# A change to a kernel

A Trainium2 kernel in raw Bass. Each change is traced through the code before it is run; then its result is given, and at the end why.

## The inputs

From the reference program:

~~~python
D_MODEL = 1024
BATCH = 1
SEQ = 128
DEPTH = 1
DEC_BATCH = 1
DEC_SEQ = 256
PAST_LEN = 128
GRID_W = 64
N_HEADS = 8
Q_LORA = 512
KV_LORA = 256
QK_NOPE = 64
QK_ROPE = 32
V_HEAD = 64
QK_HEAD = QK_NOPE + QK_ROPE
ATTN_SCALE = QK_HEAD ** -0.5
ROPE_BASE = 10000.0
Q_BLOCK = 128
FN_GROUPS = 4
FN_GROUP_W = 128
FN_WIDTH = FN_GROUPS * FN_GROUP_W
N_GROUPS = 4
EXPERTS_PER_GROUP = 4
N_EXPERTS = N_GROUPS * EXPERTS_PER_GROUP
TOP_K_EXPERTS = 2
D_EXPERT = 512
EPS = 1e-6
IN_WIDTH = Q_LORA + KV_LORA + QK_ROPE + FN_WIDTH + 2 * D_MODEL
IN_OFFSETS = (Q_LORA, Q_LORA + KV_LORA, Q_LORA + KV_LORA + QK_ROPE, Q_LORA + KV_LORA + QK_ROPE + FN_WIDTH, Q_LORA + KV_LORA + QK_ROPE + FN_WIDTH + D_MODEL)
kernel_name = "hybrid_mla_fnet_hmoe_diffusion_step"
~~~

The reference program's inputs, by name, type and shape:

~~~text
x_prompt: float32 [1, 128, 1024]
x_sample: float32 [1, 256, 1024]
cache_ckv: float32 [1, 1, 128, 256]
cache_kpe: float32 [1, 1, 128, 32]
c: float32 [1, 1024]
c_ctx: float32 [1024]
w_mod: float32 [1, 1024, 6144]
b_mod: float32 [1, 6144]
norm1_g: float32 [1, 1024]
w_in: float32 [1, 1024, 3360]
q_a_norm_g: float32 [1, 512]
w_q_b: float32 [1, 512, 768]
kv_a_norm_g: float32 [1, 256]
w_kv_b: float32 [1, 256, 1024]
q_norm_g: float32 [1, 96]
k_norm_g: float32 [1, 96]
w_attn_o: float32 [1, 512, 1024]
w_fnet: float32 [1, 512, 1024]
w_out: float32 [1, 1024, 1024]
norm2_g: float32 [1, 1024]
w_router_group: float32 [1, 1024, 4]
b_router_group: float32 [1, 4]
w_router_expert: float32 [1, 1024, 16]
b_router_expert: float32 [1, 16]
w_exp_gate: float32 [1, 16, 1024, 512]
w_exp_up: float32 [1, 16, 1024, 512]
w_exp_down: float32 [1, 16, 512, 1024]
~~~

## The kernel

This version passes the check below. Parts that the changes do not touch are left out, as marked.

~~~python
from contextlib import ExitStack
import numpy as np
import concourse.bass as bass
from concourse import mybir
F32 = mybir.dt.float32
I32 = mybir.dt.int32
ALU = mybir.AluOpType
ACT = mybir.ActivationFunctionType
AX = mybir.AxisListType
P = 128
D = 1024
KC = D // P
NT = 3
NTOK = NT * P
Q_LORA, KV_LORA, ROPE, NOPE, VH, H = 512, 256, 32, 64, 64, 8
QKH = NOPE + ROPE
FNW, FG = 512, 4
TOKW = Q_LORA + KV_LORA + ROPE + FNW
GATE0 = TOKW
GRID_W = 64
NG, EPG = 4, 4
NE = NG * EPG
DE = 512
EPS = 1e-6
SCALE = QKH ** -0.5
SLOTS = 64
MAX_TILES = NTOK // SLOTS
ALL_TILES = NE + 2 * NTOK // SLOTS
SLOT_ROWS = -(-(ALL_TILES + 1) * SLOTS // P) * P
CUT = 704
PIECE = 4096
TOKK = 5
RING1 = 4
ESLOTS = 3
C_ID, C_ONE, C_TRI, C_FS, C_SL, C_SC = 0, 128, 256, 384, 512, 1536
C_RC, C_RS, C_DESC, C_STEP, C_EARLIER = 1792, 1824, 1856, 1872, 1878
NCON = 2134
def constants():
    t = np.zeros((P, NCON), np.float64)
    i = np.arange(P)
    t[:, C_ID:C_ID + P] = np.eye(P)
    t[:, C_ONE:C_ONE + P] = 1.0
    t[:, C_TRI:C_TRI + P] = i[:, None] < i[None, :]
    t[:, C_STEP:C_STEP + 6] = np.array([-1] + [SLOTS * k for k in range(1, MAX_TILES)])[None, :]
    t[:, C_EARLIER:C_EARLIER + NE * NE] = np.tril(np.ones((NE, NE)), -1).reshape(1, -1)
    ang = 2 * np.pi * np.outer(i, i) / P
    t[:, C_FS:C_FS + P] = -np.sin(ang) / np.sqrt(P)
    s = 2 * P
    for ch in range(2):
        a = 2 * np.pi * (np.outer(i + ch * P, np.arange(s)) % s) / s
        t[:, C_SL + ch * 512:C_SL + ch * 512 + 256] = np.cos(a) / np.sqrt(s)
        t[:, C_SL + ch * 512 + 256:C_SL + ch * 512 + 512] = np.sin(a) / np.sqrt(s)
    t[:, C_SC:C_SC + P] = np.cos(ang) / np.sqrt(P)
    t[:, C_SC + P:C_SC + 2 * P] = np.sin(ang) / np.sqrt(P)
    freqs = np.float32(10000.0) ** (-np.arange(8, dtype=np.float32) / np.float32(8))
    for tt in range(2):
        pos = i + tt * P
        for ax, q in enumerate((pos // GRID_W, pos % GRID_W)):
            a = (q.astype(np.float32)[:, None] * freqs[None, :]).astype(np.float32).astype(np.float64)
            t[:, C_RC + tt * 16 + ax * 8:C_RC + tt * 16 + ax * 8 + 8] = np.cos(a)
            t[:, C_RS + tt * 16 + ax * 8:C_RS + tt * 16 + ax * 8 + 8] = np.sin(a)
    t[:, C_DESC:C_DESC + 16] = np.tile(np.arange(4, 0, -1), 4)[None, :]
    return t.astype(np.float32)
class Steps:
    def __init__(self, sem, names):
        self.sem, self.names, self.count = sem, names, 0
        self.value = {n: i + 1 for i, n in enumerate(names)}
        assert len(self.value) == len(names)
    def at(self, name):
        return self.sem, self.value[name]
    def mark(self, name):
        assert self.names[self.count] == name, (name, self.names[self.count])
        self.count += 1
        return self.sem, 1
PARTS = {"g": 2, "mod": 4}
FILL = [("g", 13), ("g", 14), ("g", 15), ("mod", 1, 0), ("mod", 1, 1), ("g", 12), ("g", 8), ("mod", 1, 2), ("g", 9), ("mod", 1, 3),
        ("g", 10), ("g", 11), ("g", 4), ("mod", 2, 0), ("g", 5), ("mod", 2, 1), ("g", 6), ("g", 7),
        ("g", 0), ("mod", 2, 2), ("g", 1), ("mod", 2, 3), ("g", 2), ("g", 3)]
FILL = [x for f in FILL for x in ([(f[0], f[1], 0), (f[0], f[1], 1)] if len(f) == 2 else [f])]
EARLY_BANK = {13: 5, 14: 6, 15: 0}
EARLY = 6
UNITS = [(h, t) for h in range(H) for t in range(NT)]
AT = [[FILL[n] for n in range(EARLY, len(FILL)) if (n - EARLY) * len(UNITS) // (len(FILL) - EARLY) == u] for u in range(len(UNITS))]
def ends(u):
    return [(k, c) for k, c, part in AT[u] if part == PARTS[k] - 1]
MIDDLE = [("tok", 0), ("T", "c"), ("tok", 1), ("T", 0), ("tok", 2), ("G", 13), ("KV", "c"), ("T", 1), ("G", 14), ("FA", 0), ("FA", 1),
          ("KV", 0), ("XK", "c"), ("QB", 0), ("T", 2), ("FA", 2), ("XK", 0), ("KV", 1), ("FA", 3), ("XQ", 0),
          ("QB", 1), ("XK", 1), ("KV", 2), ("FB", 0), ("XQ", 1), ("QB", 2), ("XK", 2), ("FB", 1), ("G", 15), ("XQ", 2)]
ROW = {"c": 3, 0: 0, 1: 1, 2: 2}
KSLOT = {"c": 0, 1: 1, 2: 2, 0: 3}
DVE_MIDDLE = [("tok", 0), ("T", "c"), ("tok", 1), ("T", 0), ("tok", 2), ("kh", "c"), ("T", 1), ("kn", "c"),
              ("kh", 0), ("kn", 0), ("T", 2), ("qn", 0), ("kh", 1), ("kn", 1), ("qn", 1), ("kh", 2), ("kn", 2), ("qn", 2)]
ACT_MIDDLE = [("tok", 0), ("tok", 1), ("tok", 2), ("vv", "c"), ("rk", "c"), ("ge", 13), ("ge", 14), ("fA", 0), ("fA", 1), ("vv", 0), ("rk", 0),
# ... lines 94 to 146 left out
def program(nc, a):
    ctx = ExitStack()
    with ctx:
        def sb(name, shape, dt=F32):
            return ctx.enter_context(nc.sbuf_tensor(name, shape, dt))
        def sem(name):
            return ctx.enter_context(nc.semaphore(name))
        con = sb("con", [P, NCON])
        x_sb = sb("x_sb", [P, NT, D])
        hT = sb("hT", [P, KC, NTOK])
        work = sb("work", [P, 5632])
        yTt = sb("yTt", [P, 1536])
        big = sb("big", [P, 9 * PIECE])
        small = sb("small", [P, 726])
        tab = sb("tab", [1, 67], I32)
        sidx = sb("sidx", [P, 6], I32)
        ident, ones = con[:, C_ID:C_ID + P], con[:, C_ONE:C_ONE + P]
        tri, steps6 = con[:, C_TRI:C_TRI + P], con[:, C_STEP:C_STEP + 6]
        earlier = con[:, C_EARLIER:C_EARLIER + NE * NE].rearrange("p (n k) -> p n k", n=NE)
        dft_c, dft_s = con[:, C_SC:C_SC + P], con[:, C_FS:C_FS + P]
        def piece(n):
            return big[:, n * PIECE:(n + 1) * PIECE]
        wqb = x_sb[:, :, :].rearrange("p a b -> p (a b)").rearrange("p (k n) -> p k n", k=4)
        vv = work[:, 0:2048].rearrange("p (s n) -> p s n", s=4)
        qaT = work[:, 2048:3584].rearrange("p (k n) -> p k n", k=4)
        ckvT = work[:, 3584:4608].rearrange("p (k r n) -> p k r n", k=2, r=4)
        ckv = work[:, 4608:5632].rearrange("p (r n) -> p r n", r=4)
        wf_a, wf_b = x_sb[:, :, :], work[:, 2048:3072]
        yT = yTt[:, :].rearrange("p (g n) -> p g n", g=4)
        misc = piece(4)
        wkvb = misc[:, 0:2048].rearrange("p (k n) -> p k n", k=2)
# ... lines 178 to 202 left out
        junk = big[:, A0 + 11424:A0 + 12448]
        g5 = piece(5)[:, 0:2048].rearrange("p (r n) -> p r n", r=2)
        wr = big[:, A0 + 11264:A0 + 11424].rearrange("p (k n) -> p k n", k=KC)
        h2T = big[:, A0 + 13312:A0 + 16384].rearrange("p (k n) -> p k n", k=KC)
        h2 = hT[:, :, :].rearrange("p a b -> p (a b)").rearrange("p (t n) -> p t n", t=NT)
        ybuf = big[:, 3 * PIECE:3 * PIECE + 6144].rearrange("p (t c n) -> p t c n", t=NT, c=2)
        xg = work[:, 0:3072].rearrange("p (s j n) -> p s j n", s=ESLOTS, j=2)
        xeT = work[:, 3072:3584].rearrange("p (i g s) -> p i g s", i=4, g=2)
        eg = work[:, 3584:3840]
        actv = work[:, 3840:4096]
        actT = work[:, 4096:4352].rearrange("p (j g s) -> p j g s", j=2, g=2)
        ye = hT[:, :, :].rearrange("p a b -> p (a b)").rearrange("p (s n) -> p s n", n=512)
        off = [0]
        def take(n):
            v = small[:, off[0]:off[0] + n]
            off[0] += n
            return v
        kvg, qng, kng, rb = take(256), take(96), take(96), take(20)
        g1T, qgT, shT, a1T = take(8), take(4), take(16), take(16)
# ... lines 222 to 226 left out
        fsl = take(6).rearrange("p (t c) -> p t c", t=NT)
# ... lines 228 to 231 left out
        ro = [4352]
        def rtake(n, pat=None, **kw):
            v = work[:, ro[0]:ro[0] + n]
            ro[0] += n
            return v.rearrange(pat, **kw) if pat else v
# ... lines 237 to 241 left out
        MM = MMf[:, 0:48].rearrange("p (t n) -> p t n", t=NT)
# ... lines 243 to 245 left out
        over = rtake(NE * 6, "p (e k) -> p e k", e=NE)
        before = rtake(NE * NE, "p (e k) -> p e k", e=NE)
        assert ro[0] <= 5632 - 99
        nt3, cum = rtake(48, "p (v n) -> p v n", v=3), rtake(51, "p (v n) -> p v n", v=3)
        B = [ctx.enter_context(nc.psum_tensor(f"bank{i}", [P, 512], F32)) for i in range(8)]
        modd = nc.dram_tensor("mod_rows", (2, 4096), F32, kind="Internal").ap()
        slots = nc.dram_tensor("slots", (SLOT_ROWS, D), F32, kind="Internal").ap()
        pe_done, v_done, a_done = sem("pe_done"), sem("dve_done"), sem("act_done")
        PE = Steps(pe_done, pe_steps())
        V = Steps(v_done, dve_order())
        A = Steps(a_done, act_order())
        zero_done = sem("zero_done")
        d_vec, d_con, d_con2, d_fnet, d_small, d_cache, d_kvb, d_qb, d_bmod = map(sem, ("d_vec", "d_con", "d_con2", "d_fnet", "d_small", "d_cache", "d_kvb", "d_qb", "d_bmod"))
        d_x = [sem(f"d_x{t}") for t in range(NT)]
        d_xre, d_mod1, d_mod2, d_bc, d_g5, d_out, d_outc = map(sem, ("d_xre", "d_mod1", "d_mod2", "d_bc", "d_g5", "d_out", "d_outc"))
        d_tokw = [sem(f"d_tokw{q}") for q in range(2)]
        d_ring = [sem(f"d_ring{i}") for i in range(RING1)]
        d_gu = [sem(f"d_gu{s}") for s in range(ESLOTS)]
        d_dn = [sem(f"d_dn{s}") for s in range(ESLOTS)]
        d_scat, d_xmore, d_ymore = map(sem, ("d_scatter", "d_xg_more", "d_y_more"))
        d_xg = [sem(f"d_xg{s}") for s in range(ESLOTS)]
        d_y0 = [sem(f"d_y_slot{s}") for s in range(ESLOTS)]
        d_gath = [sem(f"d_gather{t}") for t in range(NT)]
        all_stored = sem("all_stored")
        t_g, t_u, t_xeTp, t_xeTs = map(sem, ("t_gate", "t_up", "t_xeT_psum", "t_xeT_sbuf"))
        t_exp, t_act, t_aTp, t_aTs, t_y, t_ye = map(sem, ("t_exp", "t_act", "t_actT_psum", "t_actT_sbuf", "t_down", "t_y_sbuf"))
        fin, fin_pool, weighted, summed, gated = map(sem, ("y_ready", "y_ready_pool", "y_weighted", "y_summed", "y_gated"))
        tokw0 = big[:, A0 + 6144:A0 + 6144 + TOKK * TOKW].rearrange("p (k n) -> p k n", k=TOKK)
        win = a["w_in"][0].rearrange("(k p) n -> p k n", p=P)
        wmod = a["w_mod"][0].rearrange("(k p) n -> p k n", p=P)
        ring, n = {}, 0
        order = [("mod0", q) for q in range(4)] + [("tokw", 1), ("gate", 0), ("mod1", 0), ("mod1", 1), ("gate", 1), ("mod1", 2),
                                                   ("mod1", 3), ("gate", 2), ("mod2", 0), ("mod2", 1), ("gate", 3), ("mod2", 2),
# ... lines 279 to 281 left out
        def arrived(eng, key):
            s, k = ring[key]
            eng.wait_ge(d_ring[s], 16 * k)
        def rpiece(key, width):
            s = ring[key][0]
            return big[:, s * PIECE:s * PIECE + (PIECE // width) * width].rearrange("p (k n) -> p k n", n=width)
        used = {("mod0", q): "mod0" for q in range(4)}
        used[("tokw", 1)] = "tok 2"
        GCH = {0: [12, 13, 14, 15], 1: [8, 9, 10, 11], 2: [4, 5, 6, 7], 3: [0, 1, 2, 3]}
# ... lines 291 to 297 left out
        def routed(eng, e):
            return (eng.value_load(tab[0:1, bass.ds(16 + e, 1)], min_val=0, max_val=ALL_TILES),
                    eng.value_load(tab[0:1, bass.ds(e, 1)], min_val=1, max_val=MAX_TILES))
        block = ctx.enter_context(nc.Block())
        @block.sync
        def _(sp):
# ... lines 304 to 306 left out
            sp.dma_start(vrow[24:28, :], a["q_a_norm_g"].rearrange("b (k n) -> (b k) n", n=P)).then_inc(d_vec, 16)
            sp.dma_start(con[:, 0:128], a["const_table"][:, 0:128]).then_inc(d_con, 16)
            sp.dma_start(x_sb[:, 0, :], a["x_prompt"][0]).then_inc(d_x[0], 16)
            for q in range(4):
# ... lines 311 to 324 left out
            def load(key):
# ... lines 326 to 341 left out
                else:
                    dst, src = rpiece(key, D), a["w_attn_o"][0].rearrange("(k p) n -> p k n", p=P)
                sp.dma_start(dst, src).then_inc(d_ring[s], 16)
            wg = a["w_exp_gate"][0].rearrange("e (k p) n -> p e k n", p=P)
            wu = a["w_exp_up"][0].rearrange("e (k p) n -> p e k n", p=P)
            wd = a["w_exp_down"][0].rearrange("e (k p) n -> p e k n", p=P)
            def load_gate(e, s):
                sp.dma_start(piece(3 * s).rearrange("p (k n) -> p k n", n=DE), wg[:, e]).then_inc(d_gu[s], 16)
            def load_up(e, s):
                sp.dma_start(piece(3 * s + 1).rearrange("p (k n) -> p k n", n=DE), wu[:, e]).then_inc(d_gu[s], 16)
            def load_down(e, s):
                sp.dma_start(piece(3 * s + 2).rearrange("p (k n) -> p k n", n=D), wd[:, e]).then_inc(d_dn[s], 16)
# ... lines 354 to 356 left out
            load(("gate", 0))
            sp.dma_start(con[:, 128:NCON], a["const_table"][:, 128:NCON]).then_inc(d_con2, 16)
            sp.wait_ge(*PE.at("xT2"))
            sp.dma_start(wqb, a["w_q_b"][0].rearrange("(k p) n -> p k n", p=P)).then_inc(d_qb, 16)
# ... lines 361 to 395 left out
            sp.dma_start(wr[:, :, 0:NG], a["w_router_group"][0].rearrange("(k p) n -> p k n", p=P)).then_inc(d_bc, 16)
            sp.dma_start(wr[:, :, NG:NG + NE], a["w_router_expert"][0].rearrange("(k p) n -> p k n", p=P)).then_inc(d_bc, 16)
            load_up(0, 0)
            load_up(1, 1)
            sp.wait_ge(*PE.at("out 2 1"))
            load_down(0, 0)
            load_gate(1, 1)
            sp.wait_ge(*V.at("h2 2 1"))
            load_down(1, 1)
            load_gate(2, 2)
            def rows(t):
                t = nc.s_assert_within(t, 0, ALL_TILES - 1, skip_runtime_bounds_check_because=
                                       "16 experts' counts, 768 in all, are at most 28 tiles")
                return sp.snap(t * SLOTS)
            def load_tile(row, s, j, done):
                for g in range(2):
                    sp.dma_start(xg[SLOTS * g:SLOTS * (g + 1), s, j, :], slots[bass.ds(row, SLOTS), g * 512:(g + 1) * 512]).then_inc(done, 16)
            def load_rows(row, first, tiles, s):
                load_tile(row, s, 0, d_xg[s])
                with sp.If(tiles > 1):
                    load_tile(rows(first + 1), s, 1, d_xg[s])
                with sp.If(tiles < 2):
                    for g in range(2):
                        sp.dma_start(xg[g:g + 1, s, 1, :], a["const_table"][0:1, 0:512]).then_inc(d_xg[s], 16)
            sp.wait_ge(d_scat, 6 * 16)
            sp.wait_ge(*V.at("tab"))
            for s in range(ESLOTS):
                first, tiles = routed(sp, s)
                load_rows(rows(first), first, tiles, s)
            sp.wait_ge(*PE.at("router"))
            load_up(2, 2)
            load_down(2, 2)
            def store(T2, row, buf, done):
                sp.wait_ge(t_ye, T2)
                for g in range(2):
                    sp.dma_start(slots[bass.ds(row, SLOTS), g * 512:(g + 1) * 512], ye[SLOTS * g:SLOTS * (g + 1), buf, :]).then_inc(done, 16)
            def results(e, s, first, tiles):
                store(sp.snap(first + 2), rows(first), s, d_y0[s])
                with sp.If(tiles > 1):
                    store(sp.snap(first + 3), rows(first + 1), ESLOTS, d_ymore)
                    with sp.If(tiles > 2):
                        with sp.Fori(2, tiles) as j:
                            row = rows(first + j)
                            load_tile(row, s, 1, d_xmore)
                            store(sp.snap(first + j + 2), row, ESLOTS, d_ymore)
            def expert(e, s):
                first, tiles = routed(sp, e)
                next_first, next_tiles = routed(sp, e + ESLOTS)
                next_row, last = rows(next_first), sp.snap(first + tiles)
                def refill():
                    load_rows(next_row, next_first, next_tiles, s)
                    load_gate(e + ESLOTS, s)
                    load_up(e + ESLOTS, s)
                with sp.If(tiles < 3):
                    sp.wait_ge(t_u, last)
                    refill()
                results(e, s, first, tiles)
                with sp.If(tiles > 2):
                    refill()
                load_down(e + ESLOTS, s)
# ... lines 456 to 464 left out
            for t in range(NT):
                sp.wait_ge(fin, t + 1)
                sp.wait_ge(fin_pool, t + 1)
                dst = a["y_prompt"][0] if t == 0 else a["y_sample"][0, (t - 1) * P:t * P, :]
                sp.dma_start(dst, x_sb[:, t, :]).then_inc(d_out, 16)
            sp.wait_ge(d_out, 16 * NT)
            sp.wait_ge(d_outc, 32)
        @block.gpsimd
        def _(pool):
            nc.gpsimd.memset(c32, 0.0).then_inc(zero_done, 1)
            nc.gpsimd.memset(bmod, 0.0).then_inc(zero_done, 1)
            nc.gpsimd.memset(epsc, EPS).then_inc(zero_done, 1)
            nc.gpsimd.memset(yTt[:, 0:D], 0.0).then_inc(zero_done, 1)
            pool.wait_ge(*V.at("slots"))
            for s in range(ESLOTS):
                pool.wait_ge(d_y0[s], 16)
            pool.wait_ge(d_ymore, 16)
            for t in range(NT):
                for c in range(2):
                    nc.gpsimd.indirect_dma_start(slots, bass.IndirectOffsetOnAxis(ap=sidx[:, 2 * t + c:2 * t + c + 1], axis=0),
                                                 h2[:, t, :], None).then_inc(d_scat, 16)
            pool.wait_ge(all_stored, 1)
            for t in range(NT):
                for c in range(2):
# ... lines 489 to 498 left out
        def _(pe):
# ... lines 500 to 510 left out
            def modulation(j, bank, quarters=range(4)):
                for q in quarters:
                    arrived(pe, (f"mod{j}", q))
                    for k in (2 * q, 2 * q + 1):
                        for g in range(4):
                            i = mm(bank[32 * g:32 * g + 32, :], (c32_late if j else c32)[:, k, :],
                                   rpiece((f"mod{j}", q), 2048)[:, k % 2, 512 * g:512 * g + 512], start=(k == 0), stop=(k == KC - 1))
                return i
# ... lines 519 to 588 left out
            def heads_T(src, step):
                for h in range(H):
                    i = tr(B[5 + h // 4][0:QKH, (h % 4) * P:(h % 4 + 1) * P], src[:, h, :], ident)
                i.then_inc(*PE.mark(step))
            last_x = []
            def xk(r):
                pe.wait_ge(*V.at(f"kn {r}"))
                pe.wait_ge(*A.at(last_x[-1] if last_x else "fA 1"))
                heads_T(kh, f"XK {r}")
                last_x.append(f"kT {r}")
            def xq(t):
                pe.wait_ge(*V.at(f"qn {t}"))
                pe.wait_ge(*A.at(last_x[-1]))
                heads_T(qh, f"XQ {t}")
                last_x.append(f"qT {t}")
# ... lines 604 to 618 left out
            def fourier_ch(part):
                if part == 0:
                    pe.wait_ge(*A.at("fA 3"))
                    for pair in range(2):
                        b = (B[7], B[0])[pair]
                        mm(b[:, :], dft_c, fA[:, 2 * pair:2 * pair + 2, 0:256], start=True, stop=False)
                        i = mm(b[:, :], dft_s, fA[:, 2 * pair:2 * pair + 2, 256:512], start=False, stop=True)
                else:
                    pe.wait_ge(*A.at("yT 0"))
                    mm(B[7][:, :], dft_c, fA[:, :, 512:640], start=True, stop=False)
                    i = mm(B[7][:, :], dft_s, fA[:, :, 640:768], start=False, stop=True)
                i.then_inc(*PE.mark(f"FB {part}"))
            def scores(u):
                h, t = UNITS[u]
                if u >= 2:
                    pe.wait_ge(*A.at(f"p {u - 2}"))
                else:
                    pe.wait_ge(*A.at("qT 2"))
                k0, kn = (384, P) if t == 0 else (0, 384)
                mm(B[1 + u % 2][:, 0:kn], qT[0:QKH, h, t * P:(t + 1) * P], kT[0:QKH, h, k0:k0 + kn], start=True,
                   stop=True).then_inc(*PE.mark(f"S {u}"))
# ... lines 640 to 666 left out
            def probs_T(u):
                h, t = UNITS[u]
                pe.wait_ge(*V.at(f"pn {u}"))
                if u >= 2:
                    pe.wait_ge(*A.at(f"pT {u - 2}"))
                for kt in range(1 if t == 0 else 3):
                    i = tr(B[3 + u % 2][:, kt * P:(kt + 1) * P], probs[:, u % 2, kt * P:(kt + 1) * P], ident)
                i.then_inc(*PE.mark(f"PT {u}"))
            def pv(u):
                h, t = UNITS[u]
                pair = h // 2
                pe.wait_ge(*A.at(f"pT {u}"))
                if u % 6 == 0 and pair >= 2:
                    pe.wait_ge(*V.at(f"oT {pair - 2}"))
                slots = [3] if t == 0 else [0, 1, 2]
                o = B[5 + pair % 2][VH * (h % 2):VH * (h % 2) + VH, t * P:(t + 1) * P]
                for n, s in enumerate(slots):
                    i = mm(o, vv[:, s, h * VH:(h + 1) * VH], pT[:, u % 2, n * P:(n + 1) * P], start=(n == 0), stop=(n == len(slots) - 1))
                i.then_inc(*PE.mark(f"PV {u}"))
            def early_gate(c):
                for part in range(2):
                    fill("g", c, part)
# ... lines 689 to 714 left out
            OB = [(5, 6), (7, 0), (5, 6)]
# ... lines 716 to 726 left out
            def h2_T(t):
                if t == 2:
                    pe.wait_ge(*A.at("h2T 0"))
                b = 1 if t % 2 == 0 else 3
                for k in range(KC):
                    if k % 4 == 0:
                        pe.wait_ge(*V.at(f"h2 {t} {k // 4}"))
                    i = tr(B[b + k // 4][:, (k % 4) * P:(k % 4 + 1) * P], h2[:, t, k * P:(k + 1) * P], ident)
                i.then_inc(*PE.mark(f"h2T {t}"))
            def logits_T(t):
                pe.wait_ge(*A.at(f"h2T {t}"))
                pe.wait_ge(d_bc, 9 * 16)
                for k in range(KC):
                    i = mm(B[(0, 0, 5)[t]][0:20, t % 2 * P:t % 2 * P + P], wr[:, k, :], h2T[:, k, t * P:(t + 1) * P],
                           start=(k == 0), stop=(k == KC - 1))
                i.then_inc(*PE.mark(f"logT {t}"))
# ... lines 743 to 748 left out
            for t in range(NT):
                pe.wait_ge(*A.at(f"logT {max(t, 1)}"))
                i = tr(B[7][:, t * 32:t * 32 + 20], logT[0:20, t * P:(t + 1) * P], ident[0:20, 0:20])
            i.then_inc(*PE.mark("router"))
            pe.wait_ge(*V.at("masks"))
            mm(B[0][:, 0:64], tri, MMf, start=True, stop=False)
            for x in range(NT):
                i = mm(B[0][:, 16 + 16 * x:64], ones, MMf[:, 0:48 - 16 * x], start=False, stop=(x == NT - 1))
            i.then_inc(*PE.mark("rank"))
            pe.wait_ge(*V.at("tab"))
            def rows_T(s, j, rows_in):
                pe.wait_ge(*rows_in)
                for q in range(4):
                    i = tr(B[2][:, q * P:(q + 1) * P], xg[:, s, j, q * P:(q + 1) * P], ident)
                i.then_inc(t_xeTp, 1)
            def tile(T1, s, weights_in, between):
                wgu = big[:, 3 * s * PIECE:(3 * s + 2) * PIECE].rearrange("p (w k n) -> p w k n", w=2, k=KC)
                wdn = piece(3 * s + 2).rearrange("p (k n) -> p k n", n=D)
                pe.wait_ge(t_xeTs, T1)
                pe.wait_ge(d_gu[s], weights_in[0])
                for w in range(2):
                    for k in range(KC):
                        for g in range(2):
                            i = mm(B[4 * w][SLOTS * g:SLOTS * (g + 1), 0:256], xeT[:, k % 4, k // 4, :], wgu[:, w, k, g * 256:(g + 1) * 256],
                                   start=(k == 0), stop=(k == KC - 1))
                    i.then_inc(t_u if w else t_g, 1)
                between()
                pe.wait_ge(t_act, T1)
                for q in range(2):
                    i = tr(B[3][:, q * P:(q + 1) * P], actv[:, q * P:(q + 1) * P], ident)
                i.then_inc(t_aTp, 1)
                pe.wait_ge(t_aTs, T1)
                pe.wait_ge(d_dn[s], weights_in[1])
                pe.wait_ge(t_ye, T1)
                for f in range(4):
                    for g in range(2):
                        i = mm(B[1][SLOTS * g:SLOTS * (g + 1), :], actT[:, f % 2, f // 2, :], wdn[:, f, g * 512:(g + 1) * 512],
                               start=(f == 0), stop=(f == 3))
                i.then_inc(t_y, 1)
            def expert(e, s, n, last=False):
                first, tiles = routed(pe, e)
                more = pe.value_load(tab[0:1, bass.ds(33 + e, 1)], min_val=0, max_val=ALL_TILES)
                times = (lambda c, k: pe.snap(c * k)) if not isinstance(n, int) else (lambda c, k: c * k)
                n_gu, n_dn, n_xg = times(n, 32), times(n, 16), times(n, 64)
                s_next = (s + 1) % ESLOTS
                n_next = n_xg if s_next else times(n + 1, 64)
                def next_expert():
                    if not last:
                        rows_T(s_next, 0, (d_xg[s_next], n_next))
                def after_first():
                    with pe.If(tiles > 1):
                        rows_T(s, 1, (d_xg[s], n_xg))
                    if not last:
                        with pe.If(tiles < 2):
                            next_expert()
                def after_second():
                    if not last:
                        with pe.If(tiles < 3):
                            next_expert()
                tile(pe.snap(first + 1), s, (n_gu, n_dn), after_first)
                with pe.If(tiles > 1):
                    tile(pe.snap(first + 2), s, (n_gu, n_dn), after_second)
                    with pe.If(tiles > 2):
                        with pe.Fori(2, tiles) as j:
                            rows_T(s, 1, (d_xmore, pe.snap((more + j) * 32 - 32)))
                            tile(pe.snap(first + j + 1), s, (n_gu, n_dn), lambda: None)
                        next_expert()
            rows_T(0, 0, (d_xg[0], 64))
            with pe.Fori(0, NE // ESLOTS) as g:
                for s in range(ESLOTS):
                    expert(g * ESLOTS + s, s, g + 1)
            expert(NE - 1, (NE - 1) % ESLOTS, NE // ESLOTS + 1, last=True)
        @block.vector
        def _(v):
            ts, tt, cp, stt = nc.vector.tensor_scalar, nc.vector.tensor_tensor, nc.vector.tensor_copy, nc.vector.scalar_tensor_tensor
            def order(eng=v):
                eng.drain()
            def rsqrt(r, m, w):
                tt(w, r, r, ALU.mult)
                order()
                tt(w, w, m, ALU.mult)
                order()
                ts(w, w, -0.5, 1.5, ALU.mult, ALU.add)
                order()
                return tt(r, r, w, ALU.mult)
# ... lines 834 to 849 left out
            for t in range(NT):
                ts(x_sb[:, t, :], x_sb[:, t, :], rsx[:, t:t + 1], None, ALU.mult).then_inc(*V.mark(f"xn {t}"))
            v.wait_ge(*PE.at("mod0"))
            v.wait_ge(d_bmod, 32)
# ... lines 854 to 869 left out
            def tok(t):
                b = 1 if t % 2 == 0 else 4
                v.wait_ge(*A.at(f"rs {t}"))
                if t == 0:
                    v.wait_ge(d_small, 80)
                ts(ms[:, 8:10], ss[:, 8:10], EPS, None, ALU.add)
                order()
                rsqrt(rs[:, 8:10], ms[:, 8:10], nw[:, 8:10]).then_inc(*V.mark(f"nr {t}"))
                order()
                v.wait_ge(*A.at(f"kpe {t}"))
                stt(out=ckv[:, t, :], in0=B[b + 1][:, 0:256], scalar=rs[:, 9:10], in1=kvg, op0=ALU.mult,
                    op1=ALU.mult).then_inc(*V.mark(f"ckv {t}"))
            def lora(r):
                v.wait_ge(*PE.at(f"T {r}"))
                if r != "c":
                    for k in range(4):
                        ts(qaT[:, k, r * P:(r + 1) * P], B[7][:, k * P:(k + 1) * P], qgT[:, k:k + 1], None, ALU.mult)
                cp(ckvT[:, :, ROW[r], :], B[0][:, 0:256].rearrange("p (k n) -> p k n", k=2)).then_inc(*V.mark(f"Tev {r}"))
            def k_in(r):
                v.wait_ge(*A.at(f"vv {r}"))
                if r != "c":
                    v.wait_ge(*PE.at("XK %s" % {0: "c", 1: 0, 2: 1}[r]))
                for half in range(2):
                    cp(kh[:, 4 * half:4 * half + 4, 0:NOPE], B[3 + half][:, :].rearrange("p (h n) -> p h n", h=4)[:, :, 0:NOPE])
                if r == "c":
                    v.wait_ge(d_cache, 32)
                else:
                    v.wait_ge(*A.at(f"kpe {r}"))
                cp(kh[:, :, NOPE:QKH], kpe[:, ROW[r], :].unsqueeze(1).to_broadcast([P, H, ROPE])).then_inc(*V.mark(f"kh {r}"))
            def head_norm(x, gain, t, rs_step, step):
# ... lines 900 to 904 left out
                order()
                ts(ms[:, 0:8], ss[:, 0:8], 1.0 / QKH, EPS, ALU.mult, ALU.add).then_inc(*V.mark(rs_step))
                v.wait_ge(*A.at(rs_step))
                rsqrt(rs[:, 0:8], ms[:, 0:8], nw[:, 0:8])
# ... lines 909 to 929 left out
            def kn(r):
                head_norm(kh, kng, r, f"rk {r}", f"kn {r}")
            def qn(t):
                v.wait_ge(*A.at(f"qh {t}"))
                head_norm(qh, qng, t, f"rq {t}", f"qn {t}")
# ... lines 935 to 937 left out
            def row_max(u):
                h, t = UNITS[u]
                v.wait_ge(*PE.at(f"S {u}"))
                nc.vector.tensor_reduce(mx[:, u % 2:u % 2 + 1], B[1 + u % 2][:, 0:P if t == 0 else 384], AX.X, ALU.max)
                order()
                ts(mx[:, 2 + u % 2:3 + u % 2], mx[:, u % 2:u % 2 + 1], -SCALE, None, ALU.mult).then_inc(*V.mark(f"mx {u}"))
            def normalise(u):
                h, t = UNITS[u]
                v.wait_ge(*A.at(f"p {u}"))
                nc.vector.reciprocal(ri[:, u % 2:u % 2 + 1], sm[:, u % 2:u % 2 + 1])
                order()
                pr = probs[:, u % 2, 0:P if t == 0 else 384]
                ts(pr, pr, ri[:, u % 2:u % 2 + 1], None, ALU.mult).then_inc(*V.mark(f"pn {u}"))
            def filled(kind, c):
                if kind == "mod":
                    v.wait_ge(*PE.at(f"fill mod {c}"))
                    if c == 2:
                        v.wait_ge(d_mod1, 32)
                    tt(modrow, B[7][:, :], bmod[:, c, :], ALU.add).then_inc(*V.mark(f"modrow {c}"))
                else:
                    v.wait_ge(*A.at(f"ge {c}"))
                    ts(gates[:, c, :], gates[:, c, :], 1.0, None, ALU.add)
                    order()
                    nc.vector.reciprocal(gates[:, c, :], gates[:, c, :])
            def pair_out(pair):
                v.wait_ge(*PE.at(f"PV {6 * pair + 5}"))
                cp(oT[:, pair, :], B[5 + pair % 2][:, 0:NTOK]).then_inc(*V.mark(f"oT {pair}"))
            row_max(0)
            for u in range(len(UNITS)):
                normalise(u)
                if u + 1 < len(UNITS):
                    row_max(u + 1)
                for f in ends(u - 1) if u else [("g", c) for c in EARLY_BANK]:
                    filled(*f)
                if u and u % 6 == 0:
                    pair_out(u // 6 - 1)
            pair_out(3)
            for f in ends(len(UNITS) - 1):
                filled(*f)
            for c in range(KC):
                v.wait_ge(*PE.at(f"AF {c}"))
                order()
# ... lines 980 to 987 left out
            for t in range(NT):
# ... lines 989 to 1007 left out
                for half, o in enumerate(halves):
                    stt(out=h2[:, t, o], in0=otmp[:, o], scalar=rsx[:, c], in1=bc[:, 1, r, o], op0=ALU.mult,
                        op1=ALU.add).then_inc(*V.mark(f"h2 {t} {half}"))
            def b4(x):
                return x.unsqueeze(2).to_broadcast([P, NT, 4])
            desc = con[:, C_DESC:C_DESC + 4].unsqueeze(1).to_broadcast([P, NT, 4])
            def first_max(out, x, m):
                nc.vector.tensor_reduce(m, x, AX.X, ALU.max)
                order()
                tt(t4, x, b4(m), ALU.is_ge)
                order()
                tt(t4, t4, desc, ALU.mult)
                order()
                nc.vector.tensor_reduce(rr, t4, AX.X, ALU.max)
                order()
                tt(out, t4, b4(rr), ALU.is_equal)
                order()
# ... lines 1025 to 1053 left out
            order()
            stt(out=slot, in0=cum[:, 0, 0:16].unsqueeze(1).to_broadcast([P, NT, 16]), scalar=float(SLOTS),
                in1=B[0][:, 0:48].rearrange("p (t n) -> p t n", t=NT), op0=ALU.mult, op1=ALU.add)
            order()
            tt(M12, M12, slot.unsqueeze(1).to_broadcast([P, 2, NT, 16]), ALU.mult)
            order()
            nc.vector.tensor_reduce(fsl, M12.rearrange("p c t n -> p t c n"), AX.X, ALU.add)
            order()
            cp(sidx[:, :], fsl.rearrange("p t c -> p (t c)")).then_inc(*V.mark("slots"))
            ts(nt3[:, 1, :], nt3[:, 0, :], -2.0, 0.0, ALU.add, ALU.max)
            ts(nt3[:, 2, :], nt3[:, 0, :], -1.0, None, ALU.add)
            order()
            for w in (1, 2):
                tt(before, nt3[:, w, :].unsqueeze(1).to_broadcast([P, NE, NE]), earlier, ALU.mult)
                order()
                nc.vector.tensor_reduce(cum[:, w, 0:16], before, AX.X, ALU.add)
                order()
            tt(cum[:, :, 16:17], cum[:, :, 15:16], nt3[:, :, 15:16], ALU.add)
            order()
            cp(tab[0:1, 0:16], nt3[0:1, 0, :])
            cp(tab[0:1, 16:67], cum[0:1].rearrange("p v n -> p (v n)")).then_inc(*V.mark("tab"))
            v.wait_ge(*A.at("weights"))
            nc.vector.tensor_reduce(rsum, e2, AX.X, ALU.add)
# ... lines 1077 to 1084 left out
            v.drain().then_inc(t_ye, 1)
            def tile(T1, buf, stored):
                v.wait_ge(t_exp, T1)
                ts(eg, eg, 1.0, None, ALU.add)
                order()
                nc.vector.reciprocal(eg, eg)
                order()
                tt(eg, eg, B[0][:, 0:256], ALU.mult)
                order()
                v.wait_ge(t_u, T1)
                tt(actv, eg, B[4][:, 0:256], ALU.mult).then_inc(t_act, 1)
                v.wait_ge(*stored)
                v.wait_ge(t_y, T1)
                cp(ye[:, buf, :], B[1][:, :]).then_inc(t_ye, 1)
            def expert(e, s, n):
                first, tiles = routed(v, e)
                extra = v.value_load(tab[0:1, bass.ds(50 + e, 1)], min_val=0, max_val=ALL_TILES)
                tile(v.snap(first + 1), s, (d_y0[s], v.snap(n * 32 - 16) if not isinstance(n, int) else n * 32 - 16))
                with v.If(tiles > 1):
                    tile(v.snap(first + 2), ESLOTS, (d_ymore, v.snap(extra * 32 + 16)))
                    with v.If(tiles > 2):
                        with v.Fori(2, tiles) as j:
                            tile(v.snap(first + j + 1), ESLOTS, (d_ymore, v.snap((extra + j) * 32 - 16)))
# ... lines 1108 to 1115 left out
            v.wait_ge(d_ymore, stored)
            cp(nwx, msx).then_inc(all_stored, 1)
            v.wait_ge(d_g5, 32)
            for t in range(NT):
                y0, y1 = ybuf[:, t, 0, :], ybuf[:, t, 1, :]
                v.wait_ge(weighted, t + 1)
                stt(out=y0, in0=y1, scalar=wsl[:, t, 1:2], in1=y0, op0=ALU.mult, op1=ALU.add).then_inc(summed, 1)
                order()
                tt(y0[:, 0:CUT], y0[:, 0:CUT], g5[:, min(t, 1), 0:CUT], ALU.mult)
# ... lines 1125 to 1127 left out
        def _(act):
            av = nc.scalar.activation
            def rsqrt0(out, mean, bias=0.0):
                av(out, mean, ACT.Ln, bias=bias)
                act.drain()
                return av(out, out, ACT.Exp, scale=-0.5)
# ... lines 1134 to 1153 left out
            for q, done in enumerate(d_y0 + [d_ymore]):
                act.dma_start(slots[cuts[q] * P:cuts[q + 1] * P, :].rearrange("(c p) n -> p c n", p=P),
                              yTt[:, 0:D].unsqueeze(1).to_broadcast([P, cuts[q + 1] - cuts[q], D])).then_inc(done, 16)
            def tok(t):
                b = 1 if t % 2 == 0 else 4
# ... lines 1159 to 1164 left out
                rsqrt0(rs[:, 8:10], ss[:, 8:10], epsc).then_inc(*A.mark(f"rs {t}"))
                av(kpe[:, t, :], B[b + 1][:, 256:288], ACT.Copy).then_inc(*A.mark(f"kpe {t}"))
                av(fn[:, t, :], B[b + 2][:, :], ACT.Copy).then_inc(*A.mark(f"fn {t}"))
                act.wait_ge(*V.at(f"nr {t}"))
                if t == 2:
                    act.wait_ge(*PE.at("T 0"))
                av(qan[:, t % 2, :], B[b][:, :], ACT.Copy, scale=rs[:, 8:9]).then_inc(*A.mark(f"qan {t}"))
            def values(r):
                act.wait_ge(*PE.at(f"KV {r}"))
                for half in range(2):
                    i = av(vv[:, KSLOT[r], half * 256:(half + 1) * 256].rearrange("p (h n) -> p h n", h=4),
                           B[3 + half][:, :].rearrange("p (h n) -> p h n", h=4)[:, :, NOPE:128], ACT.Copy)
                i.then_inc(*A.mark(f"vv {r}"))
            def rstart(name):
                act.wait_ge(*V.at(name))
                rsqrt0(rs[:, 0:8], ms[:, 0:8]).then_inc(*A.mark(name))
            def q_in(t):
                act.wait_ge(*PE.at(f"QB {t}"))
                if t:
                    act.wait_ge(*PE.at(f"XQ {t - 1}"))
                for half in range(2):
                    i = av(qh[:, 4 * half:4 * half + 4, :], B[1 + half][:, 0:384].rearrange("p (h n) -> p h n", h=4), ACT.Copy)
                i.then_inc(*A.mark(f"qh {t}"))
            def heads_out(dst, lo, pstep, step):
                act.wait_ge(*PE.at(pstep))
                for half in range(2):
                    i = av(dst[0:QKH, 4 * half:4 * half + 4, lo:lo + P], B[5 + half][0:QKH, :].rearrange("p (h n) -> p h n", h=4), ACT.Copy)
                i.then_inc(*A.mark(step))
            def fourier_seq(g):
                bl, bx = (B[5], B[6]) if g < 2 else (B[7], B[0])
                act.wait_ge(*PE.at(f"FA {g}"))
                av(fA[:, g, 0:512], bl[:, :], ACT.Copy)
                av(fA[:, g, 512:768], bx[:, 0:256], ACT.Copy).then_inc(*A.mark(f"fA {g}"))
            def fourier_ch(part):
                act.wait_ge(*PE.at(f"FB {part}"))
                if part == 0:
                    for done in d_y0 + [d_ymore]:
                        act.wait_ge(done, 16)
                    for pair in range(2):
                        i = av(yT[:, 2 * pair:2 * pair + 2, P:NTOK], (B[7], B[0])[pair][:, :].rearrange("p (g n) -> p g n", g=2), ACT.Copy)
                else:
                    i = av(yT[:, :, 0:P], B[7][:, :].rearrange("p (g n) -> p g n", g=4), ACT.Copy)
                i.then_inc(*A.mark(f"yT {part}"))
            def gate_exp(c):
                act.wait_ge(*PE.at(f"fill g {c}"))
                av(gates[:, c, :], B[EARLY_BANK.get(c, 0)][:, 0:NTOK], ACT.Exp,
                   scale=-1.0).then_inc(*A.mark(f"ge {c}"))
# ... lines 1212 to 1216 left out
            def exps(u):
                h, t = UNITS[u]
                act.wait_ge(*V.at(f"mx {u}"))
                if u >= 2:
                    act.wait_ge(*PE.at(f"PT {u - 2}"))
                n = P if t == 0 else 384
                av(probs[:, u % 2, 0:n], B[1 + u % 2][:, 0:n], ACT.Exp, scale=SCALE, bias=mx[:, 2 + u % 2:3 + u % 2],
                   accum_out=sm[:, u % 2:u % 2 + 1])
                act.drain().then_inc(*A.mark(f"p {u}"))
            exps(0)
            for u in range(len(UNITS)):
# ... lines 1228 to 1235 left out
                n = P if UNITS[u][1] == 0 else 384
                av(pT[:, u % 2, 0:n], B[3 + u % 2][:, 0:n], ACT.Copy).then_inc(*A.mark(f"pT {u}"))
            def h2T_out(t):
                act.wait_ge(*PE.at(f"h2T {t}"))
                b = 1 if t % 2 == 0 else 3
                for half in range(2):
                    i = av(h2T[:, 4 * half:4 * half + 4, t * P:(t + 1) * P], B[b + half][:, :].rearrange("p (k n) -> p k n", k=4), ACT.Copy)
                i.then_inc(*A.mark(f"h2T {t}"))
# ... lines 1244 to 1250 left out
                act.drain()
                rsqrt0(rsx[:, t:t + 1], srt[:, t:t + 1], epsc).then_inc(*A.mark(f"rs2 {t}"))
                if t:
                    h2T_out(t - 1)
            h2T_out(2)
            for t in (1, 2):
                act.wait_ge(*PE.at(f"logT {t}"))
                c0, c1 = (0, 2 * P) if t == 1 else (2 * P, 3 * P)
                av(logT[0:20, c0:c1], B[0 if t == 1 else 5][0:20, 0:c1 - c0], ACT.Copy).then_inc(*A.mark(f"logT {t}"))
            act.wait_ge(*V.at("tab"))
            av(e2, e2, ACT.Exp)
            av(rd, rd, ACT.Exp).then_inc(*A.mark("weights"))
            act.wait_ge(*V.at("tab"))
            def rows_T(T1):
                act.wait_ge(t_xeTp, T1)
                av(xeT, B[2][:, :].rearrange("p (i g s) -> p i g s", i=4, g=2), ACT.Copy).then_inc(t_xeTs, 1)
            def tile(T1, between):
                act.wait_ge(t_g, T1)
                av(eg, B[0][:, 0:256], ACT.Exp, scale=-1.0).then_inc(t_exp, 1)
                between()
                act.wait_ge(t_aTp, T1)
                av(actT, B[3][:, 0:256].rearrange("p (j g s) -> p j g s", j=2, g=2), ACT.Copy).then_inc(t_aTs, 1)
            def expert(e, s, n, last=False):
                first, tiles = routed(act, e)
                def after_first():
                    if last:
                        with act.If(tiles > 1):
                            rows_T(act.snap(first + 2))
                    else:
                        rows_T(act.snap(first + 2))
                def after_second():
                    if not last:
                        with act.If(tiles < 3):
                            rows_T(act.snap(first + 3))
                tile(act.snap(first + 1), after_first)
                with act.If(tiles > 1):
                    tile(act.snap(first + 2), after_second)
                    with act.If(tiles > 2):
                        with act.Fori(2, tiles) as j:
                            rows_T(act.snap(first + j + 1))
                            tile(act.snap(first + j + 1), lambda: None)
                        if not last:
                            rows_T(act.snap(first + tiles + 1))
# ... lines 1294 to 1298 left out
            for t in range(NT):
                act.wait_ge(d_gath[t], 32)
                av(ybuf[:, t, 0, :], ybuf[:, t, 0, :], ACT.Copy, scale=wsl[:, t, 0:1]).then_inc(weighted, 1)
INS = ["x_prompt", "x_sample", "cache_ckv", "cache_kpe", "c", "c_ctx", "w_mod", "b_mod", "norm1_g", "w_in", "q_a_norm_g", "w_q_b",
       "kv_a_norm_g", "w_kv_b", "q_norm_g", "k_norm_g", "w_attn_o", "w_fnet", "w_out", "norm2_g", "w_router_group",
       "b_router_group", "w_router_expert", "b_router_expert", "w_exp_gate", "w_exp_up", "w_exp_down"]
OUTS = [("y_prompt", (1, P, D)), ("y_sample", (1, 2 * P, D)), ("new_ckv", (1, 1, P, KV_LORA)), ("new_kpe", (1, 1, P, ROPE))]
def kernel(**inputs):
# ... lines 1307 to 1310 left out
    for name in INS:
        x = np.ascontiguousarray(inputs[name])
        arrays[f"in_{name}"] = x
        aps[name] = nc.dram_tensor(f"in_{name}", x.shape, mybir.dt.from_np(x.dtype), kind="ExternalInput").ap()
    arrays["in_const_table"] = constants()
    aps["const_table"] = nc.dram_tensor("in_const_table", (P, NCON), F32, kind="ExternalInput").ap()
    for name, shape in OUTS:
        aps[name] = nc.dram_tensor(f"out_{name}", shape, F32, kind="ExternalOutput").ap()
# ... lines 1319 to 1322 left out
~~~

## The check

Each version is built for the chip and then run in the instruction-level simulator with its race detector on. The run must end, and the outputs must be finite and agree with the reference within bounds. A version can fail by a data race, a semaphore race, a deadlock, NaN or inf, wrong values, a read of memory that it has not written, or a refusal by the build. The simulator fills memory that was never written with NaN and refuses most reads of bytes that still belong to an earlier tile.

## Change 1, to the kernel above

~~~diff
--- before.py
+++ after.py
@@ -33,8 +33,8 @@
 RING1 = 4
 ESLOTS = 3
 C_ID, C_ONE, C_TRI, C_FS, C_SL, C_SC = 0, 128, 256, 384, 512, 1536
-C_RC, C_RS, C_DESC, C_STEP, C_EARLIER = 1792, 1824, 1856, 1872, 1878
-NCON = 2134
+C_RC, C_RS, C_DESC, C_STEP, C_EARLIER, C_IOTA = 1792, 1824, 1856, 1860, 1866, 2122
+NCON = 2186
 def constants():
     t = np.zeros((P, NCON), np.float64)
     i = np.arange(P)
@@ -59,7 +59,8 @@
             a = (q.astype(np.float32)[:, None] * freqs[None, :]).astype(np.float32).astype(np.float64)
             t[:, C_RC + tt * 16 + ax * 8:C_RC + tt * 16 + ax * 8 + 8] = np.cos(a)
             t[:, C_RS + tt * 16 + ax * 8:C_RS + tt * 16 + ax * 8 + 8] = np.sin(a)
-    t[:, C_DESC:C_DESC + 16] = np.tile(np.arange(4, 0, -1), 4)[None, :]
+    t[:, C_DESC:C_DESC + 4] = np.arange(4, 0, -1)[None, :]
+    t[:, C_IOTA:C_IOTA + SLOTS] = np.arange(SLOTS)[None, :]
     return t.astype(np.float32)
 class Steps:
     def __init__(self, sem, names):
@@ -162,6 +163,7 @@
         sidx = sb("sidx", [P, 6], I32)
         ident, ones = con[:, C_ID:C_ID + P], con[:, C_ONE:C_ONE + P]
         tri, steps6 = con[:, C_TRI:C_TRI + P], con[:, C_STEP:C_STEP + 6]
+        iota = con[:, C_IOTA:C_IOTA + SLOTS]
         earlier = con[:, C_EARLIER:C_EARLIER + NE * NE].rearrange("p (n k) -> p n k", n=NE)
         dft_c, dft_s = con[:, C_SC:C_SC + P], con[:, C_FS:C_FS + P]
         def piece(n):
@@ -209,6 +211,7 @@
         xg = work[:, 0:3072].rearrange("p (s j n) -> p s j n", s=ESLOTS, j=2)
         xeT = work[:, 3072:3584].rearrange("p (i g s) -> p i g s", i=4, g=2)
         eg = work[:, 3584:3840]
+        tile0 = work[:, 3584:3776].rearrange("p (t n) -> p t n", t=NT)
         actv = work[:, 3840:4096]
         actT = work[:, 4096:4352].rearrange("p (j g s) -> p j g s", j=2, g=2)
         ye = hT[:, :, :].rearrange("p a b -> p (a b)").rearrange("p (s n) -> p s n", n=512)
@@ -266,7 +269,7 @@
         d_xg = [sem(f"d_xg{s}") for s in range(ESLOTS)]
         d_y0 = [sem(f"d_y_slot{s}") for s in range(ESLOTS)]
         d_gath = [sem(f"d_gather{t}") for t in range(NT)]
-        all_stored = sem("all_stored")
+        all_stored, onehot0, gathered0, rows0 = map(sem, ("all_stored", "onehot_tile0", "gathered_tile0", "rows_tile0"))
         t_g, t_u, t_xeTp, t_xeTs = map(sem, ("t_gate", "t_up", "t_xeT_psum", "t_xeT_sbuf"))
         t_exp, t_act, t_aTp, t_aTs, t_y, t_ye = map(sem, ("t_exp", "t_act", "t_actT_psum", "t_actT_sbuf", "t_down", "t_y_sbuf"))
         fin, fin_pool, weighted, summed, gated = map(sem, ("y_ready", "y_ready_pool", "y_weighted", "y_summed", "y_gated"))
@@ -402,7 +405,6 @@
             load_gate(1, 1)
             sp.wait_ge(*V.at("h2 2 1"))
             load_down(1, 1)
-            load_gate(2, 2)
             def rows(t):
                 t = nc.s_assert_within(t, 0, ALL_TILES - 1, skip_runtime_bounds_check_because=
                                        "16 experts' counts, 768 in all, are at most 28 tiles")
@@ -410,19 +412,28 @@
             def load_tile(row, s, j, done):
                 for g in range(2):
                     sp.dma_start(xg[SLOTS * g:SLOTS * (g + 1), s, j, :], slots[bass.ds(row, SLOTS), g * 512:(g + 1) * 512]).then_inc(done, 16)
-            def load_rows(row, first, tiles, s):
-                load_tile(row, s, 0, d_xg[s])
+            def count_only(s, dst):
+                for g in range(2):
+                    sp.dma_start(dst[g:g + 1, :], a["const_table"][0:1, 0:512]).then_inc(d_xg[s], 16)
+            def second(first, tiles, s, spare):
                 with sp.If(tiles > 1):
                     load_tile(rows(first + 1), s, 1, d_xg[s])
                 with sp.If(tiles < 2):
-                    for g in range(2):
-                        sp.dma_start(xg[g:g + 1, s, 1, :], a["const_table"][0:1, 0:512]).then_inc(d_xg[s], 16)
+                    count_only(s, spare)
+            def load_rows(row, first, tiles, s):
+                load_tile(row, s, 0, d_xg[s])
+                second(first, tiles, s, xg[:, s, 1, :])
             sp.wait_ge(d_scat, 6 * 16)
             sp.wait_ge(*V.at("tab"))
             for s in range(ESLOTS):
                 first, tiles = routed(sp, s)
-                load_rows(rows(first), first, tiles, s)
+                if s:
+                    load_rows(rows(first), first, tiles, s)
+                else:
+                    count_only(0, yTt[:, 0:512])
+                    second(first, tiles, s, yTt[:, 512:1024])
             sp.wait_ge(*PE.at("router"))
+            load_gate(2, 2)
             load_up(2, 2)
             load_down(2, 2)
             def store(T2, row, buf, done):
@@ -755,12 +766,18 @@
             for x in range(NT):
                 i = mm(B[0][:, 16 + 16 * x:64], ones, MMf[:, 0:48 - 16 * x], start=False, stop=(x == NT - 1))
             i.then_inc(*PE.mark("rank"))
-            pe.wait_ge(*V.at("tab"))
+            pe.wait_ge(onehot0, 1)
+            for t in range(NT):
+                for g in range(2):
+                    i = mm(B[1][SLOTS * g:SLOTS * (g + 1), :], tile0[:, t, :], h2[:, t, g * 512:(g + 1) * 512], start=(t == 0), stop=(t == NT - 1))
+            i.then_inc(gathered0, 1)
             def rows_T(s, j, rows_in):
                 pe.wait_ge(*rows_in)
                 for q in range(4):
                     i = tr(B[2][:, q * P:(q + 1) * P], xg[:, s, j, q * P:(q + 1) * P], ident)
                 i.then_inc(t_xeTp, 1)
+            rows_T(0, 0, (rows0, 1))
+            pe.wait_ge(*V.at("tab"))
             def tile(T1, s, weights_in, between):
                 wgu = big[:, 3 * s * PIECE:(3 * s + 2) * PIECE].rearrange("p (w k n) -> p w k n", w=2, k=KC)
                 wdn = piece(3 * s + 2).rearrange("p (k n) -> p k n", n=D)
@@ -813,7 +830,6 @@
                             rows_T(s, 1, (d_xmore, pe.snap((more + j) * 32 - 32)))
                             tile(pe.snap(first + j + 1), s, (n_gu, n_dn), lambda: None)
                         next_expert()
-            rows_T(0, 0, (d_xg[0], 64))
             with pe.Fori(0, NE // ESLOTS) as g:
                 for s in range(ESLOTS):
                     expert(g * ESLOTS + s, s, g + 1)
@@ -967,7 +983,7 @@
                 normalise(u)
                 if u + 1 < len(UNITS):
                     row_max(u + 1)
-                for f in ends(u - 1) if u else [("g", c) for c in EARLY_BANK]:
+                for f in (ends(u - 1) if u else []) + [("g", c) for n, c in enumerate(EARLY_BANK) if u == 4 * n + 3]:
                     filled(*f)
                 if u and u % 6 == 0:
                     pair_out(u // 6 - 1)
@@ -1060,6 +1076,12 @@
             nc.vector.tensor_reduce(fsl, M12.rearrange("p c t n -> p t c n"), AX.X, ALU.add)
             order()
             cp(sidx[:, :], fsl.rearrange("p t c -> p (t c)")).then_inc(*V.mark("slots"))
+            for t in range(NT):
+                ts(tile0[:, t, :], iota, fsl[:, t, 0:1], None, ALU.is_equal)
+            order()
+            for t in range(NT):
+                i = stt(out=tile0[:, t, :], in0=iota, scalar=fsl[:, t, 1:2], in1=tile0[:, t, :], op0=ALU.is_equal, op1=ALU.add)
+            i.then_inc(onehot0, 1)
             ts(nt3[:, 1, :], nt3[:, 0, :], -2.0, 0.0, ALU.add, ALU.max)
             ts(nt3[:, 2, :], nt3[:, 0, :], -1.0, None, ALU.add)
             order()
@@ -1257,6 +1279,8 @@
                 act.wait_ge(*PE.at(f"logT {t}"))
                 c0, c1 = (0, 2 * P) if t == 1 else (2 * P, 3 * P)
                 av(logT[0:20, c0:c1], B[0 if t == 1 else 5][0:20, 0:c1 - c0], ACT.Copy).then_inc(*A.mark(f"logT {t}"))
+            act.wait_ge(gathered0, 1)
+            av(xg[:, 0, 0, :], B[1][:, :], ACT.Copy).then_inc(rows0, 1)
             act.wait_ge(*V.at("tab"))
             av(e2, e2, ACT.Exp)
             av(rd, rd, ACT.Exp).then_inc(*A.mark("weights"))
~~~

### Trace

**Step 1. The hunks, in order.**
- Constants: `desc` shrinks from 16 columns to 4, `C_STEP` and `C_EARLIER` move, and `C_IOTA` is added. `NCON` goes from 2134 to 2186.
- `iota` is a view of `con`.
- `tile0` is `work[:, 3584:3776]`, over the first 192 columns of `eg`.
- New semaphores are `onehot0`, `gathered0` and `rows0`.
- SP: `load_gate(2, 2)` moves behind `PE.at("router")`. `load_rows` is split. For slot 0 the two `load_tile` DMAs become count-only DMAs into `yTt`.
- PE: six matmuls into B[1], then the first `rows_T`, then the `tab` wait. The old first `rows_T`, which waited for `d_xg[0]` at 64, is gone.
- DVE: `filled` for gates 13, 14, 15 moves from u=0 to u=3, 7, 11. Six one-hot instructions follow "slots".
- ACT: B[1] is copied into `xg[:, 0, 0, :]`, incrementing `rows0`.

**Step 2. Do the constant columns overlap?** DESC is 1856..1859, STEP 1860..1865 (MAX_TILES = 6, so six values), EARLIER 1866..2121, IOTA 2122..2185. `NCON` = 2186 matches. The printed reader of `desc` takes four columns. `con[:, 128:NCON]` brings iota in the same DMA as `earlier` and `desc`, which DVE already uses. DVE's own wait on `d_con2` is in a left-out line; that one DMA covers iota too.

**Step 3. Space, in bytes per partition.** con 8744, x_sb 12288, hT 12288, work 22528, yTt 6144, big 147456, small 2904, tab 268, sidx 24: sum 212644. The Trainium skill's SBUF page gives 224 KiB less 16 KiB scratch, about 208 KiB, or about 212,800. That leaves under 200. Rounding each tensor up to 32 bytes adds 60, so it still fits.

**Step 4. Are the one-hot values right?** `fsl` holds 64·cum + rank, in fp32 whole numbers. Expert 0 has cum 0, so its first tile is slots 0..63; expert 1 starts at 64 or more, since each expert has at least one tile. `tile0[token, t, slot]` is 1 where either choice equals iota, and a token's two slots differ. The matmul sums over 128 tokens for t=0,1,2: row j of B[1] is the h2 row with slot j, or zero if none, which agrees with the zero-filled `slots`. Half g puts columns 512g.. on partitions 64g.., the layout of `load_tile`. Values agree.

**Step 5. DVE hazards in the one-hots.** The reduce into `fsl` is followed by `order()`, then the `sidx` copy, then `ts(... fsl[:, t, 0:1] ...)`. The drain stands between writer and reader. A second `order()` separates the `ts` writes from the `stt` reads. Operands are fp32 and start at partition 0, so the different-quadrant hang does not arise. `onehot0` is on the last `stt`.

**Step 6. Is work[3584:3776] free?** The printed earlier owner is `ckvT` (3584..4607), used long before the router. Router scratch begins at 4352. The next writer is ACT's `eg` after `t_g`, which PE raises after its six reads of `tile0`. Some other views are left out, so a further alias cannot be checked there.

**Step 7. B[1] and accumulation.** B[1] and B[2] were last read by `h2T_out(2)`; PE waited `A.at("h2T 2")` in `logits_T(2)`. The halves write partitions 0..63 and 64..127, two quadrants each, so one `start` does not clear the other's bits (the Trainium skill's PSUM page makes the zero region bank × quadrants). ACT reads only after `gathered0`, on the last matmul. PE next writes B[1] in `tile`, after `rows0` was waited. B[0], read by DVE for `slot`, is overwritten only after the `tab` wait.

**Step 8. ACT's write of xg[:, 0, 0, :].** This is work[0:512], once `vv`. PV is over before the output projection and h2. SP's next write there is the refill, behind `sp.wait_ge(t_u, last)` or `results`, both behind PE tiles which followed `rows0`. Ordered.

**Step 9. What went with the removed wait?** The old `rows_T` waited for `d_xg[0]` at 64, which implied `d_scat` complete, since SP issues those after `sp.wait_ge(d_scat, 6 * 16)`. `ye` and `h2` share `hT`. Can DVE's first `cp(ye[:, 0, :], ...)` now overwrite h2 while a scatter still reads it? DVE's `stored` wait is `d_y0[0]` at 16, met by the zero fill, so it gives nothing. But `t_y` follows `between()`. With tiles = 1, `after_first` runs `rows_T(1, 0, (d_xg[1], 64))`; with tiles > 1, `rows_T(0, 1, (d_xg[0], 64))`. Both counts are issued only after SP's `d_scat` wait. The lines in `after_first` close it on either branch. The gather itself only reads h2, beside a reader.

**Step 10. Counts of d_xg[0].** First round: two count-only plus two from `second`, 4·16 = 64. With tiles = 1, nobody waits for 64 before the refill adds 64; the next wait is 128 (expert 2, `times(n + 1, 64)` with n=1), which needs all eight DMAs. With tiles = 2 the wait at 64 precedes the `t_u` that releases the refill. Expert 6's refill needs expert 3's `t_u`, which is past 128. In a middle trip (n=3) the wait is 192 for three rounds. No ambiguous wait.

**Step 11. yTt as the dump.** Destinations are columns 0..511 and 512..1023, rows 0 and 1, disjoint. Zero-fill DMAs reading `yTt` were waited in ACT's `fourier_ch`; the yT matmuls precede `rank`, hence `tab`, which SP waits. No later reader is printed.

**Step 12. Deadlock.** DVE raises `onehot0` before `tab` and before waiting on "weights". PE gathers, ACT copies, PE transposes, then waits `tab`. No cycle. `t_xeTp` still gets its first increment from this `rows_T`; ACT's opening `rows_T` call is left out. The moved `load_gate(2, 2)` waits only for "router", before any expert uses it; both `d_gu[2]` increments still sum to 32.

**Step 13. The moved `filled`.** EARLY_BANK enumerates 13, 14, 15 at u=3, 7, 11. The "g" branch marks nothing, waits `ge c`, and touches only `gates[:, c, :]`; the loop over `AF` comes later. Order of "mod" marks is unchanged.

**Step 14. Weighing.** No fault followed. The riskiest point is the scatter's read of h2 against the first `ye` write, closed by `after_first`'s `d_xg` waits; next are unseen aliases of `work` and `yTt`. The forecast is a pass.

Verdict before the run: it passes the check (chance of passing: 83 in 100).

### Result

The version passed the check.

## Why change 1 passed

A near version failed with a data race:

~~~text
RaceCondition: Single-core race (core 0)
WRITE(work) without proper synchronization with prior op WRITE(work) that updates d_xg0 to 48, but this WRITE only waited on d_xg0 >= 0. Both are SDMA packets (numbered per (queue, engine) ring, over the whole run, in the order their producers registered them): prior is packets on HWDGE queue of SP (qSPDynamicHW) engines 0 (#77 on engine 0); current is packets on HWDGE queue of SP (qSPDynamicHW) engines 0,1,2,3,4,5,6,7,8,9,10,11,12,13,14,15 (#82 on engine 0): same ring (engine 0), but no packet from #77 up to (not including) #82 carries DMB or WB, and a bit on the later packet itself orders no [cut]
[cut]
~~~

From that version to this one:

~~~diff
--- before.py
+++ after.py
@@ -413,15 +413,15 @@
                 for g in range(2):
                     sp.dma_start(xg[SLOTS * g:SLOTS * (g + 1), s, j, :], slots[bass.ds(row, SLOTS), g * 512:(g + 1) * 512]).then_inc(done, 16)
-            def count_only(s, j):
+            def count_only(s, dst):
                 for g in range(2):
-                    sp.dma_start(xg[g:g + 1, s, j, :], a["const_table"][0:1, 0:512]).then_inc(d_xg[s], 16)
-            def second(first, tiles, s):
+                    sp.dma_start(dst[g:g + 1, :], a["const_table"][0:1, 0:512]).then_inc(d_xg[s], 16)
+            def second(first, tiles, s, spare):
                 with sp.If(tiles > 1):
                     load_tile(rows(first + 1), s, 1, d_xg[s])
                 with sp.If(tiles < 2):
-                    count_only(s, 1)
+                    count_only(s, spare)
             def load_rows(row, first, tiles, s):
                 load_tile(row, s, 0, d_xg[s])
-                second(first, tiles, s)
+                second(first, tiles, s, xg[:, s, 1, :])
             sp.wait_ge(d_scat, 6 * 16)
             sp.wait_ge(*V.at("tab"))
@@ -431,7 +431,6 @@
                     load_rows(rows(first), first, tiles, s)
                 else:
-                    second(first, tiles, s)
-            sp.wait_ge(t_xeTp, 1)
-            count_only(0, 0)
+                    count_only(0, yTt[:, 0:512])
+                    second(first, tiles, s, yTt[:, 512:1024])
             sp.wait_ge(*PE.at("router"))
             load_gate(2, 2)
~~~

The weak place is slot 0's first round. The old opening `rows_T(0, 0, (d_xg[0], 64))` is gone. When expert 0 has one tile, `after_first` waits only for `d_xg[1]`, so nothing waits for `d_xg[0]` before SP's refill writes `xg[:, 0, 0, :]`.

In the near version `second` supplied 16 and 32, then `count_only(0, 0)` wrote `xg[0:1, 0, 0, :]`, reaching 48, and row 1, reaching 64. The message names a prior WRITE(work) that brings `d_xg0` to 48 on one engine, against a WRITE(work) on 16 engines that waited for `d_xg0 >= 0`. Likely that is the refill's first `load_tile`, on partitions 0 to 63. `sp.wait_ge(t_u, last)` proves compute progress, not that DMA's landing. The Trainium skill's DMA page gives the deciding rule: of two DMAs on one ring, the later is not ordered after the earlier one's write; the completion semaphore orders them.

Here `count_only(0, yTt[:, 0:512])` and the spare `yTt[:, 512:1024]` send the fillers to bytes that no printed line writes or reads later. With two or more tiles, real rows do enter `xg[:, 0, 1, :]`, but `rows_T(s, 1, (d_xg[s], n_xg))` waits for 64 before the `t_u` or `t_ye` that releases the refill.

On a chip. No chip run of this version is shown, and a pass in the simulator leaves that open.

The trace in hindsight. The forecast was right. Steps 10 and 11 decided it: step 10 saw that with one tile "nobody waits for 64 before the refill adds 64", and step 11 put the fillers in disjoint halves of `yTt`. Step 10 tested semaphore counts, not the late filler write against the refill's write, and step 11 asked about a later reader, not a later writer. Step 14 ranked the scatter against `ye` as riskiest, so the real hazard was closed without being named. One sentence is inexact: step 12 says the moved `load_gate(2, 2)` "waits only for "router"", but on SP it now also stands behind `sp.wait_ge(d_scat, 6 * 16)` and the `tab` wait; neither closes a cycle, so the step's conclusion holds. Steps 6, 7, 11 and 12 leaned partly on left-out lines. The pass settles, for the simulator, the `work` and `yTt` alias doubts, and it shows that the tensors fit.

To carry over. When a semaphore wait is removed because its data now arrive another way, check every DMA still counted on that semaphore for a later write to its destination; a filler DMA is a write that needs ordering too.
